# A change to a kernel

A Trainium2 kernel in raw Bass. Each change is traced through the code before it is run; then its result is given, and at the end why.

## The inputs

From the reference program:

~~~python
D_MODEL = 1024
BATCH = 1
SEQ = 256
DEPTH = 2
HEAD_DIM = 64
RWKV_DIM = 3 * D_MODEL // 8
CONV_DIM = D_MODEL // 4
ATTN_DIM = D_MODEL - RWKV_DIM - CONV_DIM
RWKV_HEADS = RWKV_DIM // HEAD_DIM
CONV_GROUPS = CONV_DIM // HEAD_DIM
ATTN_HEADS = ATTN_DIM // HEAD_DIM
DECAY_LORA = 32
ICLR_LORA = 32
VRES_LORA = 16
GATE_LORA = 64
RWKV_IN = 3 * RWKV_DIM + DECAY_LORA + ICLR_LORA + GATE_LORA
CONV_IN = 3 * CONV_DIM
ATTN_IN = 3 * ATTN_DIM
N_IN = RWKV_IN + CONV_IN + ATTN_IN
CONV_WIDTH = 3
DILATED_PATTERNS = ((128, 1), (512, 4), (2048, 16))
ATTN_BLOCK = 128
DIL_SPAN = ATTN_BLOCK * 16
ROPE_THETA = 10000.0
D_FF = 3584
N_EXPERTS = 8
TOP_K = 2
MOE_BLOCK = 128
N_DENSE = (DEPTH + 1) // 2
N_MOE = DEPTH // 2
NORM_EPS = 1e-6
GN_EPS = 64e-5
kernel_name = 'hybrid_rwkv7_shortconv_dilatedattn_moe'
~~~

The reference program's inputs, by name, type and shape:

~~~text
x: float32 [1, 256, 1024]
mix_norm: float32 [2, 1024]
w_in: float32 [2, 1024, 3200]
tshift_mu: float32 [2, 1280]
vres_w_in: float32 [1, 1024, 16]
vres_mu: float32 [1, 16]
vres_v0: float32 [1, 384]
vres_v2: float32 [1, 16, 384]
decay_w0: float32 [2, 384]
decay_w2: float32 [2, 32, 384]
iclr_a0: float32 [2, 384]
iclr_a2: float32 [2, 32, 384]
gate_g2: float32 [2, 64, 384]
k_k: float32 [2, 384]
k_a: float32 [2, 384]
r_k: float32 [2, 6, 64]
ln_x_w: float32 [2, 384]
ln_x_b: float32 [2, 384]
conv_w: float32 [2, 3, 256]
conv_out_norm: float32 [2, 4, 64]
q_norm: float32 [2, 64]
k_norm: float32 [2, 64]
attn_out_norm: float32 [2, 6, 64]
w_o: float32 [2, 1024, 1024]
ffn_norm: float32 [2, 1024]
dense_wg: float32 [1, 1024, 3584]
dense_wu: float32 [1, 1024, 3584]
dense_wd: float32 [1, 3584, 1024]
router: float32 [1, 1024, 8]
moe_wg: float32 [1, 8, 1024, 3584]
moe_wu: float32 [1, 8, 1024, 3584]
moe_wd: float32 [1, 8, 3584, 1024]
~~~

## The kernel

This version passes the check below. Parts that the changes do not touch are left out, as marked.

~~~python
from contextlib import ExitStack
import numpy as np
import concourse.bass as bass
from concourse import mybir
F32 = mybir.dt.float32
F32R = mybir.dt.float32r
I32 = mybir.dt.int32
U32 = mybir.dt.uint32
U8 = mybir.dt.uint8
ALU = mybir.AluOpType
ACT = mybir.ActivationFunctionType
AX = mybir.AxisListType
P = 128
# ... lines 14 to 17 left out
RW = 384
NRT = RW // P
HEADS = 6
HD = 64
# ... lines 22 to 25 left out
C = 64
NC = T // C
# ... lines 28 to 58 left out
        at, n = CONST_COLS[name]
# ... lines 60 to 98 left out
    for lev in range(6):
# ... lines 100 to 104 left out
def decoder_trunk(nc, x, consts, masks, params, lora, vres_v2, w_in, w_o, dense_wg, dense_wu, dense_wd,
                  router, gains, moe_wg, moe_wu, moe_wd, h_rows, out):
    with ExitStack() as ctx:
        def sem(name):
            return ctx.enter_context(nc.semaphore(name))
        ring = ctx.enter_context(nc.sbuf_tensor("ring", [P, SLOTS, HALF], F32))
        ARENA = 26220
        arena = ctx.enter_context(nc.sbuf_tensor("arena", [P, ARENA], F32))
        mask8 = ctx.enter_context(nc.sbuf_tensor("mask8", [P, 12 * C], U8))
# ... lines 114 to 127 left out
        psum = ctx.enter_context(nc.psum_tensor("bank", [P, 8, 512], F32))
        bank = [psum[:, b, :] for b in range(8)]
# ... lines 130 to 135 left out
            def take(self, n):
                a = self.at
                self.at += n
                assert self.at <= self.size, (self.at, self.size)
                return self.ap[:, a:a + n]
        keep = Region(arena[:, :], ARENA)
# ... lines 142 to 147 left out
        hT = keep.take(KT * T).rearrange("p (k t) -> p k t", k=KT)
        small = keep.take(320)
        rms, eps, gn_eps = small[:, 300:302], small[:, 302:303], small[:, 303:304]
        conv_rms = small[:, 304:312]
        x_sums, root_of = small[:, 312:314], small[:, 314:315]
        top_gap = small[:, 160:162]
        phase = keep.at
        pT = keep.take(22 * T).rearrange("p (k t) -> p k t", k=22)
        v_att = keep.take(2 * RW).rearrange("p (b n) -> p b n", b=2)
        v_first = keep.take(NRT * T).rearrange("p (i t) -> p i t", i=NRT)
# ... lines 158 to 164 stand in the diff
        tok_all = keep.take(4 * RW)
        lora_in = keep.take(T)
        pv = keep.take(T)
        state = arena[:, keep.at - 2 * T:keep.at - 2 * T + NRT * HD].rearrange("p (i v) -> p i v", i=NRT)
        head_rn = keep.take(T)
        sq_qk = keep.take(6 * T).rearrange("p (k t) -> p k t", k=6)
        o_tok = sq_qk.rearrange("p k t -> p (k t)")[:, 0:2 * RW].rearrange("p (b h d) -> p b h d", b=2, h=HEADS)
        o_sq = sq_qk.rearrange("p k t -> p (k t)")[:, 2 * RW:4 * RW].rearrange("p (b h d) -> p b h d", b=2, h=HEADS)
        probs = [keep.take(3 * P) for _ in range(2)]
# ... lines 174 to 180 stand in the diff
        lt = over.take(ALL)
        lv = over.take(ALL)
        p1 = over.take(ALL)
        extra = Region(spare[:, :], EXTRA)
        tok_a = extra.take(2 * RW)
        tok_v = extra.take(2 * RW)
        ta_t = extra.take(NRT * T).rearrange("p (i t) -> p i t", i=NRT)
# ... lines 188 to 191 left out
        tok_k = hT.rearrange("p k t -> p (k t)")[:, 0:2 * RW]
# ... lines 193 to 218 left out
        def const(name, rows=P):
            at, n = CONST_COLS[name]
            return cst[0:rows, at:at + n]
# ... lines 222 to 224 left out
        def spread(ap, n):
            return ap.rearrange("p (a m) -> p a m", a=1).to_broadcast([ap.shape[0], n, ap.shape[1]])
# ... lines 227 to 236 left out
        def token_block(ap, h, c):
            q = c % 2 * C
            at = c // 2 * RW + h * HD
            return ap[q:q + C, at:at + HD]
        def feature_block(ap, h, c):
            e = h % 2 * HD
# ... lines 243 to 248 stand in the diff
        ones = const("ones")
        selin = const("selin").rearrange("p (t m) -> p t m", t=6)
        selout = const("selout", SEL_GROUPS[0] * SEL_STEP).rearrange("p (t m) -> p t m", t=6)
        lmask = mask8[:, :].rearrange("p (a l m) -> p a l m", a=2, l=6)
        eye = const("eye")
# ... lines 254 to 286 left out
        unit_kept = sem("unit_kept")
# ... lines 288 to 306 left out
        rope_ready = sem("rope_ready")
        inv_init = sem("inv_init")
        bonus_biased = sem("bonus_biased")
# ... lines 310 to 318 stand in the diff
        tt_done = sem("tt_done")
        inv_ready = sem("inv_ready")
        invt_ready = sem("invt_ready")
# ... lines 322 to 327 left out
        u_done = sem("u_done")
        u_ready = sem("u_ready")
        yc_done = sem("yc_done")
# ... lines 331 to 403 left out
        N_UNITS = (26, 27)
        UNIT0 = (0, 26)
        LORAS = (3, 4)
        LORA0 = (0, 3)
        def units(l):
            got = []
            for place, ch in enumerate(CHUNKS):
                mine = [("cm", n) for n in range(4 * ch, 4 * ch + 4) if n < 22]
# ... lines 412 to 415 left out
                got += [(place, *m, i == 0, i == len(mine) - 1) for i, m in enumerate(mine)]
            return got
# ... lines 418 to 424 stand in the diff
               for l in range(L) for i, ch in enumerate(SPLIT_IN)}
        WO0 = [l * 4 * (len(SPLIT_IN) + 2 + 3 * NJ) + 4 * len(SPLIT_IN) for l in range(L)]
# ... lines 427 to 431 left out
        def bank_place(l, u):
            place = units(l)[u][0]
            i = u - min(v for v, w in enumerate(units(l)) if w[0] == place)
# ... lines 435 to 441 left out
        def kept(l, kind, n):
            return UNIT0[l] + [u[1:3] for u in units(l)].index((kind, n)) + 1
# ... lines 444 to 462 left out
        slot_of, count_of, before = [], [], []
# ... lines 464 to 479 left out
        PIECES_E = 2 * PER_E
        e_count = [16 * (filled[e_slot[i]] + i // SLOTS + 1) for i in range(PER_E)]
        e_before = [user[e_slot[i]] for i in range(SLOTS)]
        place_of = {key: i for i, key in enumerate(ORDER)}
# ... lines 484 to 487 left out
        SUM_BANKS = (7, 5, 3, 5)
        WO_BANKS = (0, 1, 6, 7)
# ... lines 490 to 495 stand in the diff
        @block.sync
        def _(sp):
# ... lines 498 to 500 left out
            def fetch(kind, slot, w, j, hf):
# ... lines 502 to 504 left out
                lo, hi = CW * j, min(CW * (j + 1), w.shape[1])
# ... lines 506 to 530 left out
            def moe_pass(p):
# ... lines 532 to 543 left out
                with sp.Fori(0, NE - 1) as e:
                    done = e * PIECES_E + 2 * base
                    for i in range(AHEAD, PER_E + AHEAD):
                        sp.wait_ge(lo_ready, done + 2 * (i - SLOTS + 1))
# ... lines 548 to 557 left out
        def _(pool):
# ... lines 559 to 563 left out
            def convolution(l):
                pool.wait_ge(unit_kept, UNIT0[l] + N_UNITS[l])
# ... lines 566 to 578 left out
            pool.wait_ge(params_in, 16)
            pool.wait_ge(consts_in, 16)
            for l in range(L):
# ... lines 582 to 589 stand in the diff
                pool.wait_ge(tt_done, 10 * l + 10)
                pool.memset(y_cross[0:C, 0:RW], 0.0).then_inc(yc_zero, 1)
            def moe_pass(p):
# ... lines 593 to 632 left out
        def _(pe):
            def mm(out_, lhsT, rhs, start=True, stop=True):
                return pe.matmul(out_, lhsT, rhs, start=start, stop=stop)
# ... lines 636 to 702 left out
            def project(l, place, kind, n, first, final, u):
# ... lines 704 to 710 left out
                b, _, seen = bank_place(l, u)
                if seen:
                    pe.wait_ge(unit_kept, UNIT0[l] + seen)
# ... lines 714 to 733 left out
            def project_together(l, ch, mine, us0, hooks):
                for q in range(PIECES):
                    pe.wait_ge(lo_ready, IN0[l, ch] + q + 1)
                    if q == 0:
                        seen = max(bank_place(l, us0 + i)[2] for i in range(len(mine)))
                        if seen:
                            pe.wait_ge(unit_kept, UNIT0[l] + seen)
                    for i in range(2):
                        k = 2 * q + i
                        if ch == CHUNKS[0] and k == 0:
                            pe.wait_ge(h_high, KT * 2 * l + 1)
                            for low in range(2):
                                if low:
                                    pe.wait_ge(h_low, KT * 2 * l + 1)
                                for m, (kind, n) in enumerate(mine):
                                    b, at, _ = bank_place(l, us0 + m)
# ... lines 750 to 755 left out
                        for m, (kind, n) in enumerate(mine):
                            b, at, _ = bank_place(l, us0 + m)
# ... lines 758 to 790 left out
                                 skip_group_check=True)
                return last
            def token_major(src, u, b):
# ... lines 794 to 811 stand in the diff
                    return [(2 * i + e, c) for c2 in range(2) for i in range(NRT) for c in (2 * c2, 2 * c2 + 1)]
                def times_gram(h, c):
                    return mm(place(0, h, c, c % 2), crossed_block(gram[0], h, c), crossed_block(inv, h, c))
                def step(h, c):
                    return mm(place(6, h, c, (c + h) % 2), block_of(invT, h, c), block_of(lt, h, c))
                def step_turned(h, c):
                    return mm(place(4, h, c, c % 2), block_of(lt, h, c), block_of(invT, h, c))
                def token_products(u, b, lhs, rhs):
                    for h in range(HEADS):
                        for c in (2 * u, 2 * u + 1):
                            q = c % 2 * C
                            last = mm(bank[b][q:q + C, h * HD:(h + 1) * HD], block_of(lhs, h, c),
# ... lines 824 to 871 stand in the diff
                            last = step_turned(h, c)
                            last2 = step(h2, c2)
                        last.then_inc(tt_done, 1)
                        last2.then_inc(ti_done, 1)
                    else:
                        for h, c in blocks(0):
                            last = step_turned(h, c)
                        last.then_inc(tt_done, 1)
                        pe.wait_ge(lt_kept, 10 * l + 2 * lev)
                        pe.wait_ge(invt_ready, 12 * l + 2 * lev)
                    for h, c in blocks(1):
# ... lines 883 to 893 stand in the diff
                    pe.wait_ge(tok_kept, 8 * l + 5 + u)
                    token_major(bT, u, 6 + u)
                times_v(l, 4)
                pe.wait_ge(invt_ready, 12 * l + 12)
                for u in range(2):
                    pe.wait_ge(lv_kept, 2 * l + u + 1)
                    token_products(u, 4 + u, invT, lv).then_inc(p1_done, 1)
                pe.wait_ge(lv_kept, 2 * l + 2)
                for u in range(2):
                    for h in range(HEADS):
# ... lines 904 to 915 left out
                def outputs(chunks, lhs, rhs, first):
                    for h in range(HEADS):
# ... lines 918 to 920 left out
                                             token_block(rhs, h, c), start=first and h == 0, stop=not first,
                                             skip_group_check=True)
# ... lines 923 to 929 stand in the diff
                                      feature_block(src, h, c), state[e:e + HD, i, :])
                        last.then_inc(done, 1)
                pe.wait_ge(p1_kept, 2 * l + 1)
                pe.wait_ge(tok_kept, 8 * l + 8)
# ... lines 934 to 939 stand in the diff
                from_state(1)
                state_terms(1, tok_k, tok_v, True, False)
# ... lines 942 to 948 stand in the diff
                from_state(2)
                state_terms(2, tok_k, tok_v, True, False)
# ... lines 951 to 956 left out
                outputs((2, 3), gram[3], tok_v, True)
                spread_conv(l)
                pe.wait_ge(u_ready, 3 * l + 3)
                outputs((2, 3), gram[2], u_tok, False).then_inc(y_done, 1)
# ... lines 961 to 975 left out
            def spread_conv(l):
                pe.wait_ge(conv_ready, l + 1)
                pe.wait_ge(o_ready, HEADS * l + HEADS)
# ... lines 979 to 985 left out
            def scores(l, h):
                qT, kT = pT[:, 16:19, :], pT[:, 19:22, :]
                a = HEADS * l + h
                r = slice(h % 2 * HD, h % 2 * HD + HD)
                if h == 0:
                    pe.wait_ge(rope_ready, l + 1)
                else:
                    pe.wait_ge(sc_read, a)
                mm(bank[2][:, 0:P], qT[r, h // 2, 0:P], kT[r, h // 2, 0:P])
                last = mm(bank[2][:, P:3 * P], qT[r, h // 2, P:T], kT[r, h // 2, :])
                if h == HEADS - 1:
                    pe.wait_ge(conv_squared, l + 1)
                    for b in range(2):
                        for t in range(2):
                            at = 3 * P + b * 4 + t * 2
                            last = mm(bank[2][:, at:at + 2], conv_sq[t][:, b * P:(b + 1) * P],
                                      const("selin").rearrange("p (t r) -> p t r", t=6)[:, 0, 0:2])
                last.then_inc(sc_done, 1)
# ... lines 1004 to 1011 left out
            def times_v(l, h):
# ... lines 1013 to 1017 left out
                mm(bank[3][:, 448:512], probs_t[:, 2 * P:3 * P], v_att[:, 1, cols], False, True).then_inc(pv_done, 1)
# ... lines 1019 to 1033 left out
            def turn_output(l):
                pe.wait_ge(on_ready, l + 1)
                pe.wait_ge(o_ready, HEADS * l + HEADS)
# ... lines 1037 to 1042 left out
            for l in range(L):
# ... lines 1044 to 1066 left out
                for u, unit in enumerate(us):
# ... lines 1068 to 1078 left out
                    if at == ("cm", 7):
# ... lines 1080 to 1082 left out
                    if at == ("cm", 13):
                        head_spread(2 * l + 1, 3, (5, 6))
                    if at == ("cm", 14):
                        pe.wait_ge(bonus_in, l + 1)
# ... lines 1087 to 1092 stand in the diff
                    for m in (2 * j, 2 * j + 1):
                        out_tile(l, 6, (m,))
                        last = out_tile(l, 7, (m,), True)
# ... lines 1096 to 1186 left out
            mm(bank[6][:, 16:24], ones, sel[:, 8:16], False, True).then_inc(rank_done, 1)
# ... lines 1188 to 1297 left out
        def _(act):
# ... lines 1299 to 1303 left out
            def copy(o, i, **kw):
                return act.activation(o, i, ACT.Copy, **kw)
            def high_h(n, ks=range(KT)):
                for k in ks:
                    act.wait_ge(h_ready, KT * n + k + 1)
                    copy(h_hi[:, k, :], hT[:, k, :]).then_inc(h_high, 1)
            def split_in(l, ch, pieces=range(4)):
                for q in pieces:
# ... lines 1312 to 1315 left out
                    copy(w_hi[:, q, :], ring[:, slot_of[n], q % 2 * PIECE:(q % 2 + 1) * PIECE]).then_inc(hi_ready, 1)
            def split_out(l, i):
                k = WO_ORDER[i]
                n = halves[("o", l, k // 2, 0)]
                act.wait_ge(ring_in[slot_of[n]], count_of[n])
                act.wait_ge(pc_free, WO0[l] + i + 1)
                copy(w_hi[:, i % 4, :], ring[:, slot_of[n], k % 2 * PIECE:(k % 2 + 1) * PIECE]).then_inc(hi_ready, 1)
            def keep_rows(hf):
# ... lines 1324 to 1327 left out
                for b in range(2):
                    copy(x_tok[:, b, 512 * hf:512 * (hf + 1)], bank[ROWS_BANKS[hf][b]][:, :]).then_inc(act_turned, 1)
            def norm(n, ready, between=None):
                done, base, tiles = ready
# ... lines 1332 to 1335 left out
                for i in range(KT // tiles):
                    act.wait_ge(done, base + i + 1)
# ... lines 1338 to 1342 left out
                act.activation(rms, bank[SUM_BANKS[n]][:, 0:2], ACT.Sqrt, bias=eps, scale=1.0 / D).then_inc(rt_ready, 1)
                between(range(2, 3))
            def first_norm():
# ... lines 1346 to 1353 left out
                act.activation(rms, x_sums, ACT.Sqrt, bias=eps, scale=1.0 / D).then_inc(rt_ready, 1)
# ... lines 1355 to 1369 left out
            def keep_unit(l, kind, n):
# ... lines 1371 to 1377 left out
                else:
                    if l:
                        copy(pv_tok[:, n, :], b[:, P:P + VRES]).then_inc(pv_kept, 1)
                    ins = copy(v_att[:, n, 2 * P:3 * P], b[:, 0:P])
                ins.then_inc(unit_kept, 1)
            def keep_pair(l, ch, kind, n):
# ... lines 1384 to 1386 left out
                copy(pT[:, n:n + 2, :] if kind == "cm" else v_att[:, 0:2, 0:2 * P], b).then_inc(unit_kept, 2)
            def keep_lora(l, n, o, banks, func, bias):
                act.wait_ge(lora_done, min(LORA0[l] + n // 2 * 2 + 2, LORA0[l] + LORAS[l]))
                for i in range(NRT):
                    src = bank[banks[i // 2]][:, i % 2 * T:i % 2 * T + T]
                    if bias:
                        last = act.activation(o[:, i, :], src, func, bias=param(l, bias, i))
                    else:
                        last = copy(o[:, i, :], src)
                last.then_inc(lora_kept, 1)
            def recurrence(l):
# ... lines 1398 to 1421 stand in the diff
                        for u in range(2):
                            keep_tok(4 + u, tok_a[:, u * RW:(u + 1) * RW], 6 + u)
                    if lev >= 3:
                        output_squares(l, lev - 3)
                keep_probs(l, 4)
                for u in range(2):
                    act.wait_ge(lv_done, 2 * l + u + 1)
                    copy(lv[:, u * RW:(u + 1) * RW], bank[u][:, 0:RW]).then_inc(lv_kept, 1)
                for u in range(2):
                    keep_tok(6 + u, tok_b[:, u * RW:(u + 1) * RW], 6 + u)
                act.wait_ge(p1_done, 2 * l + 1)
                copy(u_tok[0:C, 0:RW], bank[4][0:C, 0:RW])
                copy(p1[C:P, 0:RW], bank[4][C:P, 0:RW]).then_inc(p1_kept, 1)
                act.wait_ge(p1_done, 2 * l + 2)
                copy(p1[:, RW:2 * RW], bank[5][:, 0:RW]).then_inc(p1_kept, 1)
                exponentials(l, 5)
                def keep_cross(c):
                    act.wait_ge(yc_done, 3 * l + c)
                    q, u = c % 2 * C, c // 2
                    copy(y_cross[q:q + C, u * RW:(u + 1) * RW].rearrange("p (i e d) -> p e i d", i=NRT, e=2),
                         psum[q:q + C, 0:2, 0:NRT * HD].rearrange("p e (i d) -> p e i d", i=NRT)).then_inc(
# ... lines 1443 to 1451 left out
                act.wait_ge(o_squared, HEADS * (l + 1))
                act.activation(small[:, 96:108], small[:, 96:108], ACT.Sqrt, bias=eps, scale=1.0 / HD).then_inc(on_root, 1)
# ... lines 1454 to 1458 left out
                for i in range(2):
                    act.wait_ge(conv_out, 2 * l + i + 1)
                    copy(h_hi[:, 3 + i, :], pT[:, 10 + i, :]).then_inc(conv_high, 1)
# ... lines 1462 to 1469 left out
                for i in range(NRT):
                    act.wait_ge(y_out, NRT * l + i + 1)
                    copy(h_hi[:, i, :], pT[:, i, :]).then_inc(y_high, 1)
                split_out(l, 7)
            def output_squares(l, h):
                act.wait_ge(o_ready, HEADS * l + h + 1)
# ... lines 1476 to 1488 left out
            def keep_probs(l, h):
                act.wait_ge(tp_done, HEADS * l + h + 1)
                copy(probs_t, bank[3][:, 0:3 * P]).then_inc(tp_kept, 1)
            def dense_split(kind, j, pieces=range(4)):
                for q in pieces:
# ... lines 1494 to 1497 left out
                    copy(w_hi[:, q, :], ring[:, slot_of[n], q % 2 * PIECE:(q % 2 + 1) * PIECE]).then_inc(
                        hi_ready, 1)
            def split(kind, j, at1, pieces=range(4)):
                for q in pieces:
# ... lines 1502 to 1507 left out
                    copy(w_hi[:, q, :], raw).then_inc(hi_ready, 1)
            for l in range(L):
# ... lines 1510 to 1523 left out
                act.wait_ge(unit_kept, kept(l, "cm", 21))
                act.wait_ge(mask_set, 1)
                act.activation(sq_qk, pT[:, 16:22, :], ACT.Square).then_inc(qk_sq, 1)
# ... lines 1527 to 1550 left out
                for kind, n in [("cm", n) for n in (4, 5, 6, 7, 12, 13, 14, 15)]:
                    keep_unit(l, kind, n)
                    if (kind, n) == ("cm", 5):
                        act.wait_ge(cs_ready, l + 1)
                        then(act.activation(inv_w.rearrange("p i (c t) -> p i c t", c=NC), w65[:, :, :, 1:C + 1],
                                            ACT.Exp, scale=DECAY))
# ... lines 1557 to 1562 stand in the diff
                if l:
                    act.dma_start(gain_rows, gains).then_inc(gain_in, 16)
                    split("g", 0, 0, range(0, 2))
# ... lines 1566 to 1569 left out
                    act.activation(rms, rms, ACT.Sqrt, bias=eps, scale=1.0 / D).then_inc(rt_ready, 1)
# ... lines 1571 to 1576 left out
                if l == 0:
# ... lines 1578 to 1584 left out
                    def dense_high(j):
# ... lines 1586 to 1589 left out
                        copy(da_parts(j)[0], dense_act).then_inc(da_high, 1)
# ... lines 1591 to 1601 left out
            act.activation(top_gap, top_gap, ACT.Exp).then_inc(route_exp, 1)
# ... lines 1603 to 1607 left out
            def moe_pass(p):
                def gathered(at1):
                    for f in range(2):
                        act.wait_ge(ga_done, at1 * 2 + (f + 1))
                        copy(xg_hi[:, f * CW:(f + 1) * CW], bank[1 + 2 * f][:, :]).then_inc(ga_kept, 1)
# ... lines 1613 to 1617 left out
                def turned(j, at1):
                    act.wait_ge(at_done, at1 * NJ + (j + 1))
                    copy(at_hi[:, j % 2, :], bank[6][:, :]).then_inc(at_kept, 1)
# ... lines 1621 to 1664 left out
        def _(dve):
# ... lines 1666 to 1679 left out
            def split_out(l, i):
                k = WO_ORDER[i]
                n = halves[("o", l, k // 2, 0)]
                dve.wait_ge(hi_ready, WO0[l] + i + 1)
                TT(w_lo[:, i % 4, :], ring[:, slot_of[n], k % 2 * PIECE:(k % 2 + 1) * PIECE],
                   w_hi[:, i % 4, :].bitcast(F32), ALU.subtract).then_inc(lo_ready, 1)
# ... lines 1686 to 1736 left out
                rows = slice(0, SEL_STEP * SEL_GROUPS[n % 2])
                then(TS(head_rn[rows, :], bank[b][rows, 0:T], first, second, *ops))
                dve.reciprocal(head_rn[rows, :], head_rn[rows, :]).then_inc(hs_rec, 1)
# ... lines 1740 to 1762 stand in the diff
                        keep_output(l, lev - 2)
                    for e in range(2):
                        if lev < 5:
                            dve.wait_ge(ti_done, 8 * l + 2 * (lev - 1) + e + 1)
                            dve.wait_ge(inv_ready, 10 * l + 2 * (lev - 1) + e + 1)
                            copied(half(inv, e), lmask[:, 0, lev, :], 6 + e).then_inc(inv_ready, 1)
# ... lines 1769 to 1774 stand in the diff
                for q in range(2):
                    TS(ta_t.rearrange("p i (u q t) -> p u i q t", u=2, q=2)[:, :, :, q, :],
                       bank[q][:, 0:QUAD].rearrange("p (u i t) -> p u i t", u=2, i=NRT), 1.0, None,
                       ALU.mult).then_inc(ta_kept, 1)
                def state_update(c):
                    ci = 3 * l + c
                    dve.wait_ge(st_done, ci + 1)
                    end = w65[:, :, c, C:C + 1].to_broadcast([P, NRT, HD])
# ... lines 1783 to 1788 left out
                def add_u(c):
# ... lines 1790 to 1792 left out
                    dve.wait_ge(u_done, 3 * l + c)
# ... lines 1794 to 1851 left out
                for i in range(NRT):
                    dve.wait_ge(yb_ready, NRT * l + i + 1)
                    TT(pT[:, i, :], pT[:, i, :], g_gate[:, i, :], ALU.mult).then_inc(y_out, 1)
                dve.wait_ge(y_out, NRT * (l + 1))
                for i in range(NRT):
                    dve.wait_ge(y_high, NRT * l + i + 1)
                    TT(h_lo[:, i, :], pT[:, i, :], h_hi[:, i, :].bitcast(F32), ALU.subtract).then_inc(y_low, 1)
                split_out(l, 6)
                split_out(l, 7)
            def largest_score(l, h):
# ... lines 1862 to 1869 left out
                STT(pr, bank[2][:, 0:3 * P], HD ** -0.5, const("bias"), ALU.mult, ALU.add).then_inc(sc_read, 1)
# ... lines 1871 to 1901 left out
            dve.memset(eps, NORM_EPS).then_inc(eps_set, 1)
            dve.wait_ge(params_in, 16)
            for l in range(L):
# ... lines 1905 to 1908 left out
                rT, kT, vT = pT[:, 0:3, :], pT[:, 3:6, :], pT[:, 6:9, :]
# ... lines 1910 to 1927 left out
                dve.wait_ge(unit_kept, kept(l, "cm", 9))
                shift(l, pT[:, 9:10, :], lambda i: param(l, "mu", 9), tmp1, lora_in).then_inc(lora_ready, 1)
                dve.wait_ge(lora_ready, l + 1)
                if l:
                    dve.wait_ge(unit_kept, kept(l, "vres", 0))
# ... lines 1933 to 1944 left out
                dve.wait_ge(unit_kept, kept(l, "cm", 2))
# ... lines 1946 to 1953 left out
                dve.wait_ge(unit_kept, kept(l, "cm", 5))
# ... lines 1955 to 1958 left out
                TT(tmp1, kk, kk, ALU.mult).then_inc(hs_sq, 1)
# ... lines 1960 to 1963 left out
                for i in range(NRT):
                    last = STT(kT[:, i, :], tmp2[:, i, :], 1.0, kT[:, i, :], ALU.add, ALU.mult)
                then(last)
                for i in range(NRT):
                    last = STT(tmp2[:, i, :], rT[:, i, :], param(l, "r_k", i), kT[:, i, :], ALU.mult, ALU.mult)
                last.then_inc(bonus_in, 1)
# ... lines 1970 to 1976 stand in the diff
                then(shift(l, vT, lambda i: param(l, "mu", 6 + i), tmp1))
                if l == 0:
                    then(TS(v_first, vT, 1.0, None, ALU.mult))
                else:
                    dve.wait_ge(lora_kept, LORA0[l] + 4)
                    then(TT(tmp1, v_first, vT, ALU.subtract))
                    then(TT(tmp1, tmp1, bonus, ALU.mult))
                    then(TT(vT, vT, tmp1, ALU.add))
# ... lines 1985 to 1994 left out
                TT(bonus[:, 2, :], bank[7][:, 0:T], vT[:, 2, :], ALU.mult).then_inc(bonus_ready, 1)
# ... lines 1996 to 1999 left out
                TT(bT, a_gate, inv_w, ALU.mult).then_inc(rw_ready, 1)
# ... lines 2001 to 2108 left out
            def moe_pass(p):
                def place_tokens():
                    hot16 = onehot.rearrange("p b e s -> p (b e) s")
                    TT(hot16, spread(const("iota"), 2 * NE), stretch(rank, P), ALU.is_equal).then_inc(oh_ready, 1)
# ... lines 2113 to 2223 left out
~~~

## The check

Each version is built for the chip and then run in the instruction-level simulator with its race detector on. The run must end, and the outputs must be finite and agree with the reference within bounds. A version can fail by a data race, a semaphore race, a deadlock, NaN or inf, wrong values, a read of memory that it has not written, or a refusal by the build. The simulator fills memory that was never written with NaN and refuses most reads of bytes that still belong to an earlier tile.

## Change 1, to the kernel above

~~~diff
--- before.py
+++ after.py
@@ -158,7 +158,9 @@
         w65 = keep.take(NRT * NC * (C + 1)).rearrange("p (i c t) -> p i c t", i=NRT, c=NC)
         QUAD = 2 * NRT * C
         ALL = 2 * QUAD
-        gram = [keep.take(ALL) for _ in range(4)]
+        grams = keep.take(4 * ALL)
+        gram = [grams[:, n * ALL:(n + 1) * ALL] for n in (0, 2, 1, 3)]
+        k_grams = grams[:, 2 * ALL:4 * ALL].rearrange("p (s e u x) -> p e u s x", s=2, e=2, u=2)
         inv_w, a_gate, tmp1, tmp2 = [g.rearrange("p (i t) -> p i t", i=NRT) for g in gram]
         g_gate = keep.take(NRT * T).rearrange("p (i t) -> p i t", i=NRT)
         bonus = keep.take(NRT * T).rearrange("p (i t) -> p i t", i=NRT)
@@ -174,7 +176,8 @@
         assert keep.at <= ARENA
         kk = tok_all[:, 0:2 * RW].rearrange("p (i t) -> p i t", i=NRT)
         sig_w = tok_all[:, 2 * RW:4 * RW].rearrange("p (i t) -> p i t", i=NRT)
-        aT, bT = kk, sig_w
+        aT, r_scaled, bT = kk, sig_w, pT[:, 0:NRT, :]
+        a_and_r = tok_all.rearrange("p (s i t) -> p s i t", s=2, i=NRT)
         over = Region(ring[:, FIRST_OVER:SLOTS, :].rearrange("p s n -> p (s n)"), (SLOTS - FIRST_OVER) * HALF)
         inv = over.take(ALL)
         invT = over.take(ALL)
@@ -243,6 +246,13 @@
             return ap[e:e + HD, h // 2, c * C:(c + 1) * C]
         def by_six(ap):
             return ap.rearrange("p (a t) -> p a t", t=C)
+        def wide_blocks(ap):
+            return ap.rearrange("p (u i t) -> p u i t", u=2, i=NRT)
+        def two_banks(b, s):
+            at = s * NRT * C
+            return psum[:, b:b + 2, at:at + NRT * C]
+        def spread_wide(ap):
+            return ap.rearrange("p (a b m) -> p a b m", a=1, b=1).to_broadcast([ap.shape[0], 2, NRT, ap.shape[1]])
         def half(ap, e):
             return ap[:, e * QUAD:(e + 1) * QUAD]
         ident = const("ident")
@@ -310,9 +320,9 @@
         tok_done = sem("tok_done")
         tok_kept = sem("tok_kept")
         gram_done = sem("gram_done")
-        raw_kept = sem("raw_kept")
+        k_kept = sem("k_kept")
+        b_kept = sem("b_kept")
         raw_masked = sem("raw_masked")
-        g4_kept = sem("g4_kept")
         lt_done = sem("lt_done")
         lt_kept = sem("lt_kept")
         ti_done = sem("ti_done")
@@ -418,7 +428,7 @@
         SPLIT_IN = (4, 5, 2, 0, 1)
         TOGETHER = (4, 5, 2, 0)
         UNIT_BANKS = {4: (0, 0, 1, 1), 5: (2, 2, 3, 3), 6: (0, 1, 0), 2: (2, 2, 3, 3), 0: (0, 0, 1, 1), 1: (2, 3, 0, 1),
-                      3: (2, 3, 0, 1)}
+                      3: (2, 3, 1, 0)}
         SINGLE = (10, 11)
         SINGLE0 = (0, 10)
         IN0 = {(l, ch): l * 4 * (len(SPLIT_IN) + 2 + 3 * NJ) + 4 * i
@@ -490,6 +500,7 @@
         TURN_AT = 2
         ROWS_BANKS = ((2, 3), (4, 0))
         TURN_BANKS = (2, 3, 4, 5)
+        TOKEN_TAILS = (4, 0)
         WARM = 5
         N_INPUTS = 4
         block = ctx.enter_context(nc.Block())
@@ -582,8 +593,11 @@
                 pool.wait_ge(unit_done, SINGLE0[l] + SINGLE[l])
                 pool.tensor_copy(by_six(inv), spread(eye, 2 * HEADS)).then_inc(inv_init, 1)
                 pool.tensor_copy(by_six(invT), spread(eye, 2 * HEADS)).then_inc(inv_init, 1)
-                for n, mask in ((1, "strict"), (2, "incl")):
-                    pool.wait_ge(raw_kept, 2 * l + n)
+                pool.wait_ge(b_kept, 2 * l + 2)
+                pool.tensor_tensor(by_six(gram[2]), by_six(gram[2]), spread(const("incl"), 2 * HEADS),
+                                   ALU.mult).then_inc(raw_masked, 1)
+                pool.wait_ge(k_kept, 2 * l + 2)
+                for n, mask in ((1, "strict"), (3, "incl")):
                     pool.tensor_tensor(by_six(gram[n]), by_six(gram[n]), spread(const(mask), 2 * HEADS),
                                        ALU.mult).then_inc(raw_masked, 1)
                 convolution(l)
@@ -794,18 +808,21 @@
                 for i in range(NRT):
                     last = pe.transpose(bank[b][:, i * P:(i + 1) * P], src[:, i, u * P:(u + 1) * P], ident)
                 last.then_inc(tok_done, 1)
+            def token_tails(src, u):
+                for i in range(NRT):
+                    last = pe.transpose(bank[TOKEN_TAILS[u] + i][:, 3 * P:4 * P], src[:, i, u * P:(u + 1) * P], ident)
+                last.then_inc(tok_done, 1)
             def recurrence(l):
-                kT, vT, rT = pT[:, 3:6, :], pT[:, 6:9, :], pT[:, 0:3, :]
-                def gram_product(x1, x2, b0, crossed=False, heads=(0, 1)):
-                    for u in range(2):
-                        for i in range(NRT):
-                            for c in (2 * u, 2 * u + 1):
-                                for e in heads:
-                                    h = 2 * i + e
-                                    q = (c + h) % 2 * C if crossed else c % 2 * C
-                                    last = mm(bank[b0 + e][q:q + C, (u * NRT + i) * C:(u * NRT + i + 1) * C],
-                                              feature_block(x1, h, c), feature_block(x2, h, c))
-                    return last
+                kT, vT = pT[:, 3:6, :], pT[:, 6:9, :]
+                def pairs_of(heads):
+                    return [(2 * i + e, 2 * u + q) for u in range(2) for i in range(NRT) for q in range(2) for e in heads]
+                def narrow(x1, x2, b, h, c):
+                    q, at = (c + h) % 2 * C, (c // 2 * NRT + h // 2) * C
+                    return mm(bank[b][q:q + C, at:at + C], feature_block(x1, h, c), feature_block(x2, h, c))
+                def with_a_and_r(x, b, h, c):
+                    q, e = c % 2 * C, h % 2 * HD
+                    o = bank[b + c // 2][q:q + C, 0:2 * NRT * C].rearrange("p (s i t) -> p s i t", s=2, i=NRT)
+                    return mm(o[:, :, h // 2, :], feature_block(x, h, c), a_and_r[e:e + HD, :, h // 2, c * C:(c + 1) * C])
                 def place(b, h, c, q):
                     return bank[b + h % 2][q * C:(q + 1) * C, (c // 2 * NRT + h // 2) * C:(c // 2 * NRT + h // 2 + 1) * C]
                 def blocks(e):
@@ -824,48 +841,62 @@
                                       token_block(rhs, h, c))
                     return last
                 pe.wait_ge(hs_used, 2 * l + 2)
-                token_major(vT, 0, 5)
-                token_major(vT, 1, 6)
-                pe.wait_ge(unit_kept, UNIT0[l] + N_UNITS[l])
-                scores(l, 0)
-                for u in range(2):
-                    pe.wait_ge(tok_kept, 8 * l + u + 1)
-                    token_major(kT, u, 5 + u)
                 pe.wait_ge(rw_ready, l + 1)
                 pe.wait_ge(bonus_ready, l + 1)
-                pe.wait_ge(tok_kept, 8 * l + 4)
-                gram_product(bT, aT, 4, True).then_inc(gram_done, 1)
-                gram_product(aT, bT, 6, True).then_inc(gram_done, 1)
-                gram_product(bT, aT, 0, False, (1,)).then_inc(gram_done, 1)
+                pe.wait_ge(unit_kept, kept(l, "cm", 14))
+                for (h, c), (h2, c2) in zip(pairs_of((0,)), pairs_of((1,))):
+                    with_a_and_r(bT, 4, h, c)
+                    last = narrow(bT, aT, 1, h2, c2)
+                last.then_inc(gram_done, 1)
+                for h, c in pairs_of((0, 1)):
+                    last = narrow(aT, bT, 6 + h % 2, h, c)
+                last.then_inc(gram_done, 1)
                 pe.wait_ge(sc_read, HEADS * l + 1)
-                gram_product(kT, aT, 2).then_inc(gram_done, 1)
+                for h, c in pairs_of((0,)):
+                    last = with_a_and_r(kT, 2, h, c)
+                last.then_inc(gram_done, 1)
+                pe.wait_ge(unit_kept, UNIT0[l] + N_UNITS[l])
+                token_tails(vT, 0)
+                token_tails(vT, 1)
                 for lev in range(1, 6):
-                    pe.wait_ge(inv_ready, 10 * l + 2 * lev)
                     if lev == 1:
-                        pe.wait_ge(invt_ready, 12 * l + 2)
-                    for (h, c), (h2, c2) in zip(blocks(0), blocks(1)):
-                        last = times_gram(h, c)
-                        last2 = times_gram(h2, c2)
-                    last.then_inc(lt_done, 1)
-                    last2.then_inc(lt_done, 1)
-                    if lev == 1:
-                        gram_product(kT, rT, 6).then_inc(gram_done, 1)
-                        pe.wait_ge(raw_kept, 2 * l + 1)
-                        gram_product(bT, rT, 2).then_inc(gram_done, 1)
+                        pe.wait_ge(inv_ready, 10 * l + 1)
+                        for h, c in blocks(0):
+                            last = times_gram(h, c)
+                        last.then_inc(lt_done, 1)
+                        pe.wait_ge(k_kept, 2 * l + 1)
+                        for h, c in pairs_of((1,)):
+                            last = with_a_and_r(bT, 2, h, c)
+                        last.then_inc(gram_done, 1)
+                        pe.wait_ge(inv_ready, 10 * l + 2)
+                        for h, c in blocks(1):
+                            last = times_gram(h, c)
+                        last.then_inc(lt_done, 1)
+                    else:
+                        pe.wait_ge(inv_ready, 10 * l + 2 * lev)
+                        for (h, c), (h2, c2) in zip(blocks(0), blocks(1)):
+                            last = times_gram(h, c)
+                            last2 = times_gram(h2, c2)
+                        last.then_inc(lt_done, 1)
+                        last2.then_inc(lt_done, 1)
                     if lev >= 2:
                         times_v(l, lev - 2)
                     if lev == 5:
                         scores(l, 5)
                         token_major(aT, 0, 6)
                         token_major(aT, 1, 7)
-                    if lev == 1:
-                        pe.wait_ge(g4_kept, l + 1)
                     pe.wait_ge(lt_kept, 10 * l + 2 * (lev - 1) + 1)
                     pe.wait_ge(invt_ready, 12 * l + 2 * (lev - 1) + 1)
                     if lev < 5:
                         for h, c in blocks(0):
                             last = step(h, c)
                         last.then_inc(ti_done, 1)
+                        if lev == 1:
+                            pe.wait_ge(invt_ready, 12 * l + 2)
+                            pe.wait_ge(b_kept, 2 * l + 2)
+                            for h, c in pairs_of((1,)):
+                                last = with_a_and_r(kT, 2, h, c)
+                            last.then_inc(gram_done, 1)
                         pe.wait_ge(lt_kept, 10 * l + 2 * lev)
                         pe.wait_ge(invt_ready, 12 * l + 2 * lev)
                         for (h, c), (h2, c2) in zip(blocks(0), blocks(1)):
@@ -883,11 +914,15 @@
                         last = step_turned(h, c)
                     last.then_inc(tt_done, 1)
                     if lev == 1:
-                        pe.wait_ge(raw_kept, 2 * l + 2)
+                        pe.wait_ge(k_kept, 2 * l + 2)
                     turn_probs(l, lev - 1)
                     if lev < 5:
                         scores(l, lev)
-                pe.wait_ge(raw_masked, 2 * l + 1)
+                    if lev == 1:
+                        for u in range(2):
+                            pe.wait_ge(tok_kept, 8 * l + u + 1)
+                            token_tails(kT, u)
+                pe.wait_ge(raw_masked, 3 * l + 2)
                 for u in range(2):
                     token_products(u, u, gram[1], tok_v).then_inc(lv_done, 1)
                 for u in range(2):
@@ -923,7 +958,7 @@
                     return last
                 def from_state(c):
                     q = c % 2 * C
-                    for src, b, done in ((ta_t, 6, u_done), (rT, 0, yc_done)):
+                    for src, b, done in ((ta_t, 6, u_done), (r_scaled, 0, yc_done)):
                         for h in range(HEADS):
                             i, e = h // 2, h % 2 * HD
                             last = mm(bank[b + h % 2][q:q + C, i * HD:(i + 1) * HD],
@@ -934,6 +969,7 @@
                 state_terms(0, tok_k, tok_v, True, False)
                 state_terms(0, tok_b, u_tok, False, True).then_inc(st_done, 1)
                 pe.wait_ge(p1_kept, 2 * l + 2)
+                pe.wait_ge(raw_masked, 3 * l + 3)
                 outputs((0, 1), gram[3], tok_v, True)
                 pe.wait_ge(ta_kept, 2 * l + 2)
                 pe.wait_ge(st_ready, 3 * l + 1)
@@ -942,7 +978,6 @@
                 turn_probs(l, 5)
                 pe.wait_ge(u_ready, 3 * l + 1)
                 state_terms(1, tok_b, u_tok, False, True).then_inc(st_done, 1)
-                pe.wait_ge(raw_masked, 2 * l + 2)
                 outputs((0, 1), gram[2], u_tok, False)
                 pe.wait_ge(st_ready, 3 * l + 2)
                 pe.wait_ge(yc_kept, 3 * l + 1)
@@ -1087,6 +1122,8 @@
                         for i in range(NRT):
                             last = mm(bank[(4, 7)[i // 2]][:, i % 2 * T:i % 2 * T + T], const("pair"), tmp2[:, i, :])
                         last.then_inc(bonus_sum, 1)
+                        pe.wait_ge(unit_kept, kept(l, "cm", 12))
+                        scores(l, 0)
                 recurrence(l)
                 out_tile(l, 5, range(KT)).then_inc(pc_free, 1)
                 for j in range(4):
@@ -1398,24 +1435,35 @@
                 def keep_tok(n, o, b):
                     act.wait_ge(tok_done, 8 * l + n + 1)
                     copy(o, bank[b][:, 0:RW]).then_inc(tok_kept, 1)
-                def keep_raw(n, b0):
-                    act.wait_ge(gram_done, 6 * l + (4, 6)[n])
-                    for e in range(2):
-                        last = copy(half(gram[1 + n], e), bank[b0 + e][:, 0:QUAD])
-                    last.then_inc(raw_kept, 1)
-                for n, tok in enumerate((tok_v, tok_k)):
-                    for u in range(2):
-                        keep_tok(2 * n + u, tok[:, u * RW:(u + 1) * RW], 5 + u)
+                def keep_tails(n, o, u):
+                    act.wait_ge(tok_done, 8 * l + n + 1)
+                    b = TOKEN_TAILS[u]
+                    copy(o.rearrange("p (i t) -> p i t", i=NRT), psum[:, b:b + NRT, 3 * P:4 * P]).then_inc(tok_kept, 1)
+                def keep_b(n, e, b):
+                    act.wait_ge(gram_done, 5 * l + n)
+                    copy(half(gram[2], e).rearrange("p (u x) -> p u x", u=2), two_banks(b, 1)).then_inc(b_kept, 1)
+                def keep_k(n, e):
+                    act.wait_ge(gram_done, 5 * l + n)
+                    copy(k_grams[:, e], psum[:, 2:4, 0:2 * NRT * C].rearrange("p u (s x) -> p u s x", s=2)).then_inc(
+                        k_kept, 1)
+                def keep_lt(lev, e):
+                    act.wait_ge(lt_done, 10 * l + 2 * (lev - 1) + e + 1)
+                    copy(half(lt, e), bank[e][:, 0:QUAD]).then_inc(lt_kept, 1)
+                keep_b(1, 0, 4)
                 exponentials(l, 0)
-                keep_raw(0, 2)
+                keep_k(3, 0)
                 for lev in range(1, 6):
                     if lev >= 2:
                         keep_probs(l, lev - 2)
-                    for e in range(2):
-                        act.wait_ge(lt_done, 10 * l + 2 * (lev - 1) + e + 1)
-                        copy(half(lt, e), bank[e][:, 0:QUAD]).then_inc(lt_kept, 1)
+                    keep_lt(lev, 0)
                     if lev == 1:
-                        keep_raw(1, 2)
+                        keep_b(4, 1, 2)
+                    keep_lt(lev, 1)
+                    if lev == 1:
+                        keep_k(5, 1)
+                        for n, tok in enumerate((tok_v, tok_k)):
+                            for u in range(2):
+                                keep_tails(2 * n + u, tok[:, u * RW:(u + 1) * RW], u)
                     else:
                         exponentials(l, lev - 1)
                     if lev == 5:
@@ -1557,6 +1605,7 @@
                         act.activation(w65, w65, ACT.Exp, scale=-DECAY).then_inc(w_ready, 1)
                     if (kind, n) == ("cm", 12):
                         root(2 * l + 1)
+                        act.activation(root_of, eps, ACT.Exp)
                     if n in (7, 12, 13, 14):
                         split_out(l, (7, 12, 13, 14).index(n))
                 recurrence(l)
@@ -1740,23 +1789,21 @@
             def recurrence(l):
                 def copied(ap, mask, b):
                     return dve.copy_predicated(by_six(ap), spread(mask, 6), by_six(bank[b][:, 0:QUAD]))
-                def masked(n, e, mask, b):
-                    return TT(by_six(half(gram[n], e)), by_six(bank[b][:, 0:QUAD]), spread(const(mask), 6), ALU.mult)
+                def copied_wide(ap, mask, b):
+                    return dve.copy_predicated(wide_blocks(ap), spread_wide(mask),
+                                               two_banks(b, 0).rearrange("p u (i t) -> p u i t", i=NRT))
                 largest_score(l, 0)
-                split_out(l, 2)
+                dve.wait_ge(gram_done, 5 * l + 1)
+                TT(wide_blocks(half(gram[0], 0)), two_banks(4, 0).rearrange("p u (i t) -> p u i t", i=NRT),
+                   spread_wide(const("strict")), ALU.mult)
                 dve.wait_ge(inv_init, 2 * l + 2)
-                dve.wait_ge(gram_done, 6 * l + 2)
-                for e in range(2):
-                    masked(0, e, "strict", 4 + e)
-                    copied(half(inv, e), lmask[:, 0, 0, :], 6 + e).then_inc(inv_ready, 1)
-                dve.wait_ge(gram_done, 6 * l + 3)
-                for e in range(2):
-                    copied(half(invT, e), lmask[:, 1, 0, :], (4, 1)[e]).then_inc(invt_ready, 1)
-                dve.wait_ge(gram_done, 6 * l + 5)
-                for e in range(2):
-                    last = masked(3, e, "incl", 6 + e)
-                last.then_inc(g4_kept, 1)
-                split_out(l, 3)
+                dve.wait_ge(gram_done, 5 * l + 2)
+                copied(half(inv, 0), lmask[:, 0, 0, :], 6).then_inc(inv_ready, 1)
+                copied_wide(half(invT, 0), lmask[:, 1, 0, :], 4).then_inc(invt_ready, 1)
+                TT(by_six(half(gram[0], 1)), by_six(bank[1][:, 0:QUAD]), spread(const("strict"), 6), ALU.mult)
+                copied(half(inv, 1), lmask[:, 0, 0, :], 7).then_inc(inv_ready, 1)
+                dve.wait_ge(gram_done, 5 * l + 4)
+                copied_wide(half(invT, 1), lmask[:, 1, 0, :], 2).then_inc(invt_ready, 1)
                 for lev in range(1, 6):
                     if lev >= 2:
                         largest_score(l, lev - 1)
@@ -1769,6 +1816,8 @@
                         dve.wait_ge(tt_done, 10 * l + 2 * (lev - 1) + e + 1)
                         dve.wait_ge(invt_ready, 12 * l + 2 * (lev - 1) + e + 1)
                         copied(half(invT, e), lmask[:, 1, lev, :], 4 + e).then_inc(invt_ready, 1)
+                    if lev <= 2:
+                        split_out(l, lev + 1)
                 largest_score(l, 5)
                 keep_output(l, 4)
                 dve.wait_ge(ta_done, l + 1)
@@ -1970,7 +2019,7 @@
                 dve.wait_ge(bonus_in, l + 1)
                 dve.wait_ge(w_ready, l + 1)
                 TT(kT, kT, inv_w, ALU.mult)
-                TT(rT.rearrange("p i (c t) -> p i c t", c=NC), rT.rearrange("p i (c t) -> p i c t", c=NC),
+                TT(r_scaled.rearrange("p i (c t) -> p i c t", c=NC), rT.rearrange("p i (c t) -> p i c t", c=NC),
                    w65[:, :, :, 1:C + 1], ALU.mult)
                 head_factor(2 * l + 1, 4, 1e-24, None, (ALU.max,))
                 dve.wait_ge(unit_kept, kept(l, "cm", 7))
~~~

### Trace

1. The hunks in order.
 - `grams`: one block; `gram` slots are (0, 2, 1, 3); `k_grams` covers slots 2 and 3.
 - `r_scaled` takes `sig_w`, `bT` moves to `pT[:, 0:3]`; `a_and_r` views `tok_all`.
 - Helpers `wide_blocks`, `two_banks`, `spread_wide`.
 - Semaphores `k_kept`, `b_kept` replace `raw_kept`, `g4_kept`.
 - `UNIT_BANKS[3]` becomes (2, 3, 1, 0); `TOKEN_TAILS = (4, 0)`.
 - Pool masks gram 2, then 1 and 3.
 - PE: tail transposes, new gram products, reordered level 1, `raw_masked` waits, `r_scaled` in `from_state`, `scores(l, 0)` moved to the cm 14 hook.
 - ACT: `keep_tails`, `keep_b`, `keep_k`, `keep_lt`, an extra Exp.
 - DVE: new masking and predicated copies; `split_out` 2 and 3 moved into levels 1 and 2; `r_scaled` written in place of `rT`.

2. Layout. ALL = 768, QUAD = 384, NRT*C = 192. `gram[1]` is slot 2 and `gram[3]` slot 3, so `k_grams` s=0 is gram 1 and s=1 is gram 3. Within a slot the order is e, u, x of 192, matching `half`. The total taken from `keep` is unchanged. `tmp1` is still gram 2 and `a_gate` gram 1, so the aliases keep their names and only addresses move.

3. `with_a_and_r`: `o` is columns 0:384 viewed as (s=2, i=3, t=64). The matmul has 64 stationary columns and a moving [64, 2, 64], N = 128, output within one bank. Both operands start at partition e, 0 or 64. s=0 is aT (`kk`, first half of `tok_all`), s=1 is `r_scaled`. Legal and consistent.

4. Are the products the same numbers? The old gram 0 used crossed rows q = (c+h)%2; for even h that is c%2, so banks 4 and 5, s=0, serve both gram 0 half 0 and invT half 0. For odd h, `narrow(bT, aT, 1, ...)` gives the crossed block in bank 1 for gram 0 half 1. The uncrossed one, `with_a_and_r(bT, 2, ...)`, gives invT half 1 through `copied_wide(half(invT, 1), lmask[:, 1, 0, :], 2)`. `narrow(aT, bT, 6 + h % 2, ...)` equals the old crossed product. `two_banks(b, 1)` is columns 192:384, bT with r, gram 2. kT gives gram 1 and gram 3. Values agree.

5. Does moving bT over rT destroy rT early? The r_k product and the `r_scaled` multiply both precede `TT(bT, a_gate, inv_w, ALU.mult).then_inc(rw_ready, 1)` on DVE, with a `head_factor` and waits between. PE waits `rw_ready` first. The last bT read, `token_major(bT, u, 6 + u)`, precedes the y work that refills `pT`. `r_scaled` must live until the last `from_state`; whether `tok_b` or `u_tok` share `tok_all` is in left-out lines, so that stays open.

6. Counts per layer. `gram_done`: five increments on PE, waited as 1 to 5. `b_kept`: ACT 2. `k_kept`: ACT 2. `raw_masked`: Pool 3; gram 2, 1, 3 give 3l+1, +2, +3. PE waits 3l+2 before gram 1 is read and 3l+3 before gram 3; gram 2 follows. `inv_ready` 2+8 = 10, `invt_ready` 2+10 = 12, `lt_done` 10, `tok_done` 8. For l = 1, for example, `gram_done` starts at 5 and is waited at 6 to 10. All close.

7. Bank bytes at entry. Bank 1 held cm 14: `pe.wait_ge(unit_kept, kept(l, "cm", 14))` covers it. Banks 4, 5, 6, 7 held head and bonus sums: `hs_used` and `bonus_ready`. Banks 2 and 3 held scores and cm 13: `sc_read` and the same `unit_kept`. Bank 0 held cm 15: the N_UNITS wait precedes `times_gram`.

8. Level 1. bT odd heads overwrite banks 2 and 3 after `k_kept` 2l+1. kT odd heads overwrite them after `invt_ready` 12l+2 (DVE) and `b_kept` 2l+2 (ACT), both readers. `times_gram` odd goes to bank 1 after `inv_ready` 10l+2, which DVE raises after reading bank 1. `step` into bank 6 follows `inv_ready` 1; `step_turned` into bank 4 follows `invt_ready` 1 and `lt_kept`, which ACT raises after `keep_b(1, 0, 4)`. `turn_probs` and `scores(l, 1)` follow `k_kept` 2l+2. No byte is overwritten early.

9. Tails. vT goes to columns 384:512 of banks 4, 5, 6 and 0, 1, 2; every other product there ends at 384. kT waits for `tok_kept` 8l+u+1. `scores(l, 5)` later writes bank 2 from 384, after `lt_kept` values ACT raises past `keep_tails`. The bytes are ordered.

10. Is a bank itself shared at once? After `gram_done` 5l+1, DVE reads banks 4 and 5 at 0:192 while ACT reads them at 192:384, and `token_tails(vT, 0)` writes 384:512 of 4 to 6 with no wait on either. The PSUM page of the Trainium skill warns that two engines in one bank and quadrant collide on silicon even at disjoint columns. The check here is the simulator. The code already packs disjoint columns (`bank[3][:, 448:512]` beside `bank[3][:, 0:3 * P]`), but whether a guard separates those two is left out. This is a real hardware hazard; whether the check's detector counts it is not settled by the printed lines.

11. Does any transpose clear a live accumulation? The gram, step and tail products are single products. The clearing rule on the same page touches bits, not data, so nothing read here changes.

12. Deadlock. `scores(l, 0)` sits after the `bonus_sum` increment. Its needs are `rope_ready` and cm 12, and ACT keeps cm 12 before its `root(2 * l + 1)`, whose spread PE issued at cm 13. The `rope_ready` producer is left out; Pool's printed loop reaches no rope before its mask waits, and DVE's printed waits before recurrence need no cm 15. ACT's kT tails wait for PE, which needs `turn_probs(l, 0)` and `scores(l, 1)`; `exponentials(l, 0)` precedes them on ACT. No cycle is visible.

13. Moved `split_out(l, 2)` and `(l, 3)` keep DVE order before pieces 6 and 7, and `lo_ready` is still raised for each. Could ring bytes of piece 3 be overwritten by `lt`? `lt` was already written by ACT without ordering against the old `split_out(l, 3)`, so nothing new arises; `lv` and `p1` come after level 5.

14. Operand legality. `spread_wide` and `two_banks` give three free dimensions [2, 3, 64]; the `keep_k` copy has [2, 2, 192]. Each VectorE instruction has one PSUM input. Pool touches only SBUF. `act.activation(root_of, eps, ACT.Exp)` reads `eps`, set at the start by `dve.memset(eps, NORM_EPS)`, and writes a scratch column. Nothing to refuse.

15. Weighing. Arithmetic, counts and byte ordering close. The riskiest new access is the tail write into banks 4 to 6, which is disjoint by column (3P to 4P against 0 to 384). The remaining doubts are bank sharing, if the detector works by bank, and the hidden places of `u_tok` and `tok_b`; either would be a data race. The forecast is a pass, with a data race as the main alternative.

Verdict before the run: it passes the check (chance of passing: 62 in 100).

### Result

The version failed with a data race.

~~~text
PsumBankConflict: PSUM bank conflict (core 0): Activation READ(bank) and the earlier DVE READ(bank) both use PSUM bank 4, partitions 0-31, and nothing orders them: the earlier instruction is DVE instruction #122 and engine Activation is only synchronized with DVE instructions through #117.
Prior Instruction I-12542 : DVE TensorTensor wait:S[gram_done]>=1 out=[dt.float32@arena_set+16526:[[26220, 128], [1, 384]]] in=[dt.float32@bank_set+2048:[[4096, 128], [512, 2], [1, 192]], dt.float32@arena_set+1024:[[26220, 128], [0, 2], [0, 3], [1, 64]]] op=AluOpType.mult 
Current Instruction I-10124 : ACT Activation wait:S[gram_done]>=1 out=[dt.float32@arena_set+17294:[[26220, 128], [1, 384]]] in=[dt.float32@bank_set+2240:[[4096, 128], [512, 2], [1, 192]], 0, 1, 0] func=ActivationFunctionType.Copy  update:S[b_kept]++1
~~~

## Trying a fix

Step 10 found it: I-12542 is the `strict` TensorTensor in bank 4 (DVE #122), I-10124 is `keep_b(1, 0, 4)`, and Activation is synchronized only through #117. Order is needed there, at the second `b_kept` pair, and for tails, whose sharing recurs; kept banks 0 and 1 serve.

~~~diff
--- before.py
+++ after.py
@@ -501,5 +501,4 @@
         ROWS_BANKS = ((2, 3), (4, 0))
         TURN_BANKS = (2, 3, 4, 5)
-        TOKEN_TAILS = (4, 0)
         WARM = 5
         N_INPUTS = 4
@@ -809,8 +808,4 @@
                     last = pe.transpose(bank[b][:, i * P:(i + 1) * P], src[:, i, u * P:(u + 1) * P], ident)
                 last.then_inc(tok_done, 1)
-            def token_tails(src, u):
-                for i in range(NRT):
-                    last = pe.transpose(bank[TOKEN_TAILS[u] + i][:, 3 * P:4 * P], src[:, i, u * P:(u + 1) * P], ident)
-                last.then_inc(tok_done, 1)
             def recurrence(l):
                 kT, vT = pT[:, 3:6, :], pT[:, 6:9, :]
@@ -857,6 +852,4 @@
                 last.then_inc(gram_done, 1)
                 pe.wait_ge(unit_kept, UNIT0[l] + N_UNITS[l])
-                token_tails(vT, 0)
-                token_tails(vT, 1)
                 for lev in range(1, 6):
                     if lev == 1:
@@ -875,4 +868,6 @@
                     else:
                         pe.wait_ge(inv_ready, 10 * l + 2 * lev)
+                        if lev <= 3:
+                            pe.wait_ge(tok_kept, 8 * l + 2 * (lev - 1))
                         for (h, c), (h2, c2) in zip(blocks(0), blocks(1)):
                             last = times_gram(h, c)
@@ -919,8 +914,7 @@
                     if lev < 5:
                         scores(l, lev)
-                    if lev == 1:
+                    if lev <= 2:
                         for u in range(2):
-                            pe.wait_ge(tok_kept, 8 * l + u + 1)
-                            token_tails(kT, u)
+                            token_major((vT, kT)[lev - 1], u, u)
                 pe.wait_ge(raw_masked, 3 * l + 2)
                 for u in range(2):
@@ -1436,8 +1430,4 @@
                     act.wait_ge(tok_done, 8 * l + n + 1)
                     copy(o, bank[b][:, 0:RW]).then_inc(tok_kept, 1)
-                def keep_tails(n, o, u):
-                    act.wait_ge(tok_done, 8 * l + n + 1)
-                    b = TOKEN_TAILS[u]
-                    copy(o.rearrange("p (i t) -> p i t", i=NRT), psum[:, b:b + NRT, 3 * P:4 * P]).then_inc(tok_kept, 1)
                 def keep_b(n, e, b):
                     act.wait_ge(gram_done, 5 * l + n)
@@ -1462,9 +1452,10 @@
                     if lev == 1:
                         keep_k(5, 1)
-                        for n, tok in enumerate((tok_v, tok_k)):
-                            for u in range(2):
-                                keep_tails(2 * n + u, tok[:, u * RW:(u + 1) * RW], u)
                     else:
                         exponentials(l, lev - 1)
+                    if lev <= 2:
+                        tok = (tok_v, tok_k)[lev - 1]
+                        for u in range(2):
+                            keep_tok(2 * (lev - 1) + u, tok[:, u * RW:(u + 1) * RW], u)
                     if lev == 5:
                         for u in range(2):
@@ -1795,4 +1786,5 @@
                 largest_score(l, 0)
                 dve.wait_ge(gram_done, 5 * l + 1)
+                dve.wait_ge(b_kept, 2 * l + 1)
                 TT(wide_blocks(half(gram[0], 0)), two_banks(4, 0).rearrange("p u (i t) -> p u i t", i=NRT),
                    spread_wide(const("strict")), ALU.mult)
@@ -1804,4 +1796,5 @@
                 copied(half(inv, 1), lmask[:, 0, 0, :], 7).then_inc(inv_ready, 1)
                 dve.wait_ge(gram_done, 5 * l + 4)
+                dve.wait_ge(b_kept, 2 * l + 2)
                 copied_wide(half(invT, 1), lmask[:, 1, 0, :], 2).then_inc(invt_ready, 1)
                 for lev in range(1, 6):
~~~

The three DVE reads of shared gram banks now follow ACT's `b_kept`. The v and k transposes fill banks 0 and 1 only after `lt_kept`, and the next `times_gram` waits for `tok_kept` 8l+2 or 8l+4; eight token counts per layer remain. ACT's keeps follow the exponentials that PE needs, so no cycle is visible. Left-out aliases of `tok_b`, `u_tok` or `root_of` could still hide a second fault, so a pass is likely but not sure. Chance of passing: 75 in 100.

The patched version passed the check.

The run confirms the cure: the added `b_kept` waits put the DVE reads of the shared banks, three with the `strict` TensorTensor and the two `copied_wide` calls, after ACT's, and the v and k transposes use banks 0 and 1 in turn with `times_gram`, though no hunk was run alone and the patched version was not run on a chip. It gives up the overlap of the two readers and the packing of the transposes into spare columns. The `gram_done` waits beside the `b_kept` waits are now redundant. The message reported only the first pair of reads; the second pair and the tails are read from the code.

## Why change 1 failed

The deciding rule is on the Trainium skill's PSUM page: two engines must be ordered per bank and quadrant, reads against reads included. Before the change ACT's `keep_raw` drained banks 2 and 3 while DVE drained others, and PE waited `tok_kept` 8l+4 before reusing the token banks.

A chip is exposed too: that page measured ScalarE-read with VectorE-read raising `PSUM_COLLISION` and returning wrong data when they overlap.

The trace in hindsight. Step 10 held the rule and the pair, then left open whether the check's detector counts them. The message settles that: it counts by PSUM bank and partitions, reads against reads included.

Step 15 then kept bank sharing only as a remaining doubt and forecast a pass against the rule that step 10 had cited. Steps 8 and 9 tested bytes only. Step 8 missed that DVE's `copied_wide(half(invT, 1), ..., 2)` and ACT's `keep_b(4, 1, 2)` both wake on `gram_done` 5l+4 in banks 2 and 3, the same fault again. Step 9 passed `token_tails(vT, 0)`, which writes banks 4 to 6 under DVE and ACT reads. The patched version orders the first by `b_kept` and removes the second.

To carry over. When a change lets two engines use one PSUM bank and quadrant, to read or to write, look for an order between those accesses, direct or through other waits; disjoint columns and a shared producer semaphore do not give it.
